# A change to a kernel

A Trainium2 kernel in raw Bass. Each change is traced through the code before it is run; then its result is given, and at the end why.

## The inputs

From the reference program:

~~~python
D_MODEL = 1024
BATCH = 1
SEQ = 512
DEPTH = 2
DEC_BATCH = 1
DEC_SEQ = 256
PAST_LEN = 128
GRID_W = 64
EPS = 1e-6
GLA_HEADS = 4
GLA_KEY_DIM = D_MODEL // 2
GLA_VALUE_DIM = D_MODEL
GLA_DK = GLA_KEY_DIM // GLA_HEADS
GLA_DV = GLA_VALUE_DIM // GLA_HEADS
GATE_RANK = 16
GATE_NORMALIZER = 16.0
GLA_CHUNK = 64
ATT_HEAD_DIM = 64
ATT_Q_HEADS = D_MODEL // ATT_HEAD_DIM
ATT_KV_HEADS = 4
ATT_GROUP = ATT_Q_HEADS // ATT_KV_HEADS
ATT_Q_DIM = ATT_Q_HEADS * ATT_HEAD_DIM
ATT_KV_DIM = ATT_KV_HEADS * ATT_HEAD_DIM
ROPE_AXIS_DIM = ATT_HEAD_DIM // 2
ROPE_THETA = 10000.0
Q_BLOCK = 128
IN_SIZES = (GLA_KEY_DIM, GLA_KEY_DIM, GLA_VALUE_DIM, GATE_RANK, GATE_RANK, GLA_VALUE_DIM,
            ATT_Q_DIM, ATT_KV_DIM, ATT_KV_DIM, ATT_Q_DIM, D_MODEL, D_MODEL)
IN_DIM = sum(IN_SIZES)
kernel_name = 'hybrid_gla_axial_gqa_encoder'
_drawn_inputs = setup_inputs
def setup_inputs(seed: int = 0) -> dict:
    key = jax.random.key(seed)
    ks = jax.random.split(key, 16)
    f32 = jnp.float32
    nrm = lambda k, shape, s: jax.random.normal(k, shape, f32) * s
    return {
        'x_prompt': nrm(ks[0], (BATCH, SEQ, D_MODEL), 1.0),
        'x_sample': nrm(ks[1], (DEC_BATCH, DEC_SEQ, D_MODEL), 1.0),
        'norm_g': 1.0 + nrm(ks[2], (DEPTH, D_MODEL), 0.02),
        'w_in': nrm(ks[3], (DEPTH, D_MODEL, IN_DIM), D_MODEL ** -0.5),
        'w_gate_f': nrm(ks[4], (DEPTH, GATE_RANK, GLA_KEY_DIM), GATE_RANK ** -0.5),
        'b_gate_f': nrm(ks[5], (DEPTH, GLA_KEY_DIM), 0.1),
        'w_gate_b': nrm(ks[6], (DEPTH, GATE_RANK, GLA_KEY_DIM), GATE_RANK ** -0.5),
        'b_gate_b': nrm(ks[7], (DEPTH, GLA_KEY_DIM), 0.1),
        'gla_norm_g': 1.0 + nrm(ks[8], (DEPTH, GLA_DV), 0.02),
        'q_norm_g': 1.0 + nrm(ks[9], (DEPTH, ATT_HEAD_DIM), 0.02),
        'k_norm_g': 1.0 + nrm(ks[10], (DEPTH, ATT_HEAD_DIM), 0.02),
        'w_branch_a': nrm(ks[11], (DEPTH, GLA_VALUE_DIM, D_MODEL), GLA_VALUE_DIM ** -0.5),
        'w_branch_b': nrm(ks[12], (DEPTH, ATT_Q_DIM, D_MODEL), ATT_Q_DIM ** -0.5),
        'w_out': nrm(ks[13], (DEPTH, D_MODEL, D_MODEL), D_MODEL ** -0.5),
        'final_norm_g': 1.0 + nrm(ks[14], (D_MODEL,), 0.02),
    }
def setup_inputs(seed=0):
    import zlib
    import numpy as np
    out = dict(_drawn_inputs(seed))
    spreads = {}
    factors = {'norm_g': 2.878,
     'b_gate_f': 3.768,
     'b_gate_b': 4.066,
     'gla_norm_g': 6.425,
     'q_norm_g': 8.0,
     'k_norm_g': 8.0,
     'final_norm_g': 2.877}
    for name, (base, spread) in spreads.items():
        noise = np.random.default_rng([zlib.crc32(name.encode()), seed]).standard_normal(out[name].shape)
        drawn = base * np.exp(spread * noise) if base else spread * noise
        out[name] = __import__('jax').numpy.asarray(drawn.astype(out[name].dtype))
    for name, factor in factors.items():
        out[name] = (out[name] * factor).astype(out[name].dtype)
    return out
~~~

## The kernel

This version passes the check below. Parts that the changes do not touch are left out, as marked.

~~~python
from contextlib import contextmanager
import numpy as np
import concourse.bass as bass
from concourse import mybir
F32 = mybir.dt.float32
F32R = mybir.dt.float32r
U8 = mybir.dt.uint8
ALU = mybir.AluOpType
ACT = mybir.ActivationFunctionType
AX = mybir.AxisListType
P = 128
D = 1024
# ... lines 13 to 31 left out
GROUP = AH // KVH
GRID_W, ROPE_THETA = 64, 10000.0
UNITS = NTP + 1
# ... lines 35 to 44 left out
BG_BANK = 5
# ... lines 46 to 49 left out
def spread(first, steps, *parts):
    done, at_step = [], 0
    for last, tiles in parts:
        n = last - at_step
        done += [first + -(-(tiles - first) * (i + 1) // n) for i in range(n)]
        at_step, first = last, tiles
    assert len(done) == steps
    return done
def start_steps(block, first, done, blocks):
    return {i: -1 if i * NT < first else next((n for n, d in enumerate(done) if i * NT < d), len(done))
            for i in range(block, block + blocks)}
GLA_FIRST = KT * NT
GLA_STEPS = len(LEVELS) + 1
GLA_GROUPS = 2 * GH + 1
GLA_TURN = GLA_FIRST + BG_TILES
GLA_DONE = spread(GLA_FIRST, GLA_STEPS, (1, GLA_FIRST + 4), (5, GLA_FIRST + KT * NT), (9, GLA_TURN - 6), (GLA_STEPS, GLA_TURN))
# ... lines 66 to 69 left out
ATT_DONE = [[first + sum(tiles[:n + 1]) for n in range(GROUP * UNITS)] for first, tiles in zip(ATT_FIRST, ATT_TILES)]
ATT_DONE = [[u + (u % NT in (1, 5)) for u in done] for done in ATT_DONE]
ATT_PIECE = [done.index(KT * NT) for done in ATT_DONE]
for done, n in zip(ATT_DONE, ATT_PIECE):
    assert done[-1] == BG_TILES - ATT_TAIL and done[n - 1] == KT * NT - 2
Q_SLOT = 0, 1, 2, 0
Q_PARTS = [{3: (0, 1), 6: (2, 3), last: (4, 5)} for last in (11, 8, 8, 8)]
PAIR_END = (1, 3, 4)
ATT_START = [start_steps(0, first, done, BG_BLOCKS) for first, done in zip(ATT_FIRST, ATT_DONE)]
GLA_START = start_steps(GLA_FIRST // NT, GLA_FIRST, GLA_DONE, BG_BLOCKS)
# ... lines 80 to 89 left out
PER_TURN = {
    "sync gla projections": {
        "w_lo_done": 8, "w_used": 8},
    "sync gla background": {
        "w_lo_done": 16, "w_used": 16},
    "sync rope background": {
        "w_lo_done": 8, "w_used": 8},
    "sync attention background": {
# ... lines 98 to 103 left out
    "tensor rope background": {
# ... lines 105 to 124 left out
class Counts:
# ... lines 126 to 131 left out
    def skip(self, name, by):
        self.base.setdefault(name, self.start.get(name, 0))
        self.n[name] = self.n.get(name, 0) + by
# ... lines 135 to 138 left out
    def repeat(self, times, loop):
        per = PER_TURN.get(f"{self.who} {loop}", {})
        with self.eng.Fori(0, times) as i:
# ... lines 142 to 149 left out
            for name in self.n:
                by = self.n[name] - (0 if name in per else n.get(name, 0))
# ... lines 152 to 155 left out
        for name in self.n:
            self.base[name] = base.get(name, self.start.get(name, 0))
            self.n[name] = n.get(name, 0) + times * found.get(name, 0)
# ... lines 159 to 237 left out
        self.q_turned = sem("q_turned")
# ... lines 239 to 250 left out
def trunk(nc, x_prompt, x_sample, norm_g, w_in, w_gate_f, b_gate_f, w_gate_b, b_gate_b, gla_norm_g,
# ... lines 252 to 361 left out
    with nc.Block() as block:
        @block.sync
        def _(sp):
# ... lines 365 to 419 left out
            for layer in range(DEPTH):
# ... lines 421 to 426 left out
                with at.repeat(GH - 1, "gla background") as h:
# ... lines 428 to 438 left out
                with at.repeat(4, "rope background") as i:
                    load_group(w_in, layer, i * BGW + C_ZA, BGW)
                with at.repeat(KVH, "attention background") as g:
# ... lines 442 to 458 left out
        def _(pe):
# ... lines 460 to 478 left out
            def background(start, stop, bank0=BG_BANK, spare=0, turned=0):
                for u in range(start, stop):
                    i, t = divmod(u, NT)
                    k = i % KT
                    if t == 0:
                        pe.wait_ge(s.w_lo_done, at("w_lo_done"))
                    end = t == NT - 1
                    if i == 0:
                        t = (t + turned) % NT
                    if turned and u == NT - turned:
                        pe.wait_ge(s.drained, at.peek("drained", 0))
                    if k == 0 and t % 2 == 0:
                        pe.wait_ge(s.bg_free, at.peek("bg_free", 1 - 3 * spare))
                        at.skip("bg_free", 1)
                    out = ps[:, bank0 * HALF + t * BGW:bank0 * HALF + (t + 1) * BGW]
                    tok = slice(t * P, (t + 1) * P)
                    mm(out, act_hi[:, k, tok], w_hi[:, k % RING, 0:BGW], start=(k == 0 and t % 2 == 0), stop=False, skip_group_check=True)
                    mm(out, act_hi[:, k, tok], w_lo[:, k % RING, 0:BGW], start=False, stop=False, skip_group_check=True)
                    last = mm(out, act_lo[:, k, tok], w_hi[:, k % RING, 0:BGW], start=False, stop=(k == KT - 1), skip_group_check=True)
                    if end:
                        last.then_inc(s.w_used, 1)
# ... lines 500 to 586 left out
                        tok = slice((first + n) * P, (first + n + 1) * P)
                        last = three_passes(bank(b), o_hi[:, k, tok], o_lo[:, k, tok], w_hi[:, i % RING, :],
                                            w_lo[:, i % RING, :], k == 0, k == KT - 1)
                        if k == KT - 1:
                            last.then_inc(s.gemm_ready, 1)
                    (last if k < KT - 1 else pe.drain()).then_inc(s.w_used, 1)
                    turns(i)
                at.skip("drained", 2 * NH)
            def turn_normed(t, half, base, spare=0):
                if half == 0:
                    pe.wait_ge(s.hn_ready, at("hn_ready"))
                turn_step(hn[:, t % NH, half * HALF:(half + 1) * HALF], half, base, spare)
            def gemm_features():
                for k in range(KT):
                    pe.wait_ge(s.w_lo_done, at("w_lo_done"))
                    for b in range(8):
                        if k == 0:
                            pe.wait_ge(s.drained, at.peek("drained", QK1_FREE[b]))
                        col = slice(b // 2 * P, (b // 2 + 1) * P)
                        tok = slice(b % 2 * FH, (b % 2 + 1) * FH)
                        last = three_passes(bank(b, FH), w_hi[:, k % RING, col], w_lo[:, k % RING, col],
                                            act_hi[:, k, tok], act_lo[:, k, tok], k == 0, k == KT - 1)
                        if k == KT - 1:
                            last.then_inc(s.gemm_ready, 1)
                    (last if k < KT - 1 else pe.drain()).then_inc(s.w_used, 1)
                at.skip("drained", 8)
            def turn_step(src, m, base=6, spare=0):
                pe.wait_ge(s.turn_free, at.peek("turn_free", 1 - spare))
                at.skip("turn_free", 1)
                for j in range(4):
                    last = nc.tensor.transpose(ps[:, (base + m % 2) * HALF + j * P:(base + m % 2) * HALF + (j + 1) * P],
                                               src[:, j * P:(j + 1) * P], ident[:])
                last.then_inc(s.turned, 1)
            def half_of(src, half):
                return lambda t: turn_step(src[:, t, half * HALF:(half + 1) * HALF], t)
            def first_gates(d):
                if d == 0:
                    pe.wait_ge(s.gla_fix, at("gla_fix"))
                    pe.wait_ge(s.drained, at.peek("drained", 0))
                else:
                    pe.wait_ge(s.gate_used, at("gate_used"))
                for start, n in ((0, HALF), (HALF, TOK - HALF)):
                    z = Z_BANK * HALF + start
                    last = mm(ps[:, z:z + n], wg_fix[:, d, :], gl_t[:, start:start + n], start=True, stop=True)
                last.then_inc(s.gate_ready, 1)
            def gla_gates():
                pe.wait_ge(s.gla_fix, at("gla_fix"))
                pe.wait_ge(s.o_read, at("o_read"))
                for d, start, n in ((0, 0, HALF), (0, HALF, TOK - HALF), (1, 0, TOK - HALF), (1, TOK - HALF, HALF)):
                    z = 2 * HALF + d * TOK + start
                    last = mm(ps[:, z:z + n], wg_fix[:, d, :], gl_t[:, start:start + n], start=True, stop=True)
                last.then_inc(s.gate_ready, 1)
            def gla_levels(h, done, more):
                for n in range(GLA_STEPS):
                    pe.wait_ge(s.prod_free, at("prod_free"))
                    if n != 1:
                        pe.wait_ge(s.k_ready, at("k_ready"))
                    if n > 0:
                        pe.wait_ge(s.q_ready, at("q_ready"))
                    span = LEVELS[max(n - 1, 0)]
                    if span == 256:
                        for j in range(NTP):
                            i0, of = (2 * P, 0) if j < 2 else (0, 1)
                            last = mm(ps[:, j * 2 * P:(j + 1) * 2 * P], scaled[:, 4, j * P:(j + 1) * P],
                                      scaled[:, of, i0:i0 + 2 * P], start=True, stop=True)
                    elif span == 128:
                        for j in range(NT):
                            i = j ^ 1
                            last = mm(ps[:, j * P:(j + 1) * P], scaled[:, 4, j * P:(j + 1) * P],
                                      scaled[:, j % 2, i * P:(i + 1) * P], start=True, stop=True)
                    else:
                        chunk = QUARTER if span < QUARTER else CHUNK
                        for c in range(0, TOK, chunk):
                            to = c
                            if n == 0:
                                rhs = view(qk_t, h * (2 * TOK) + c, (1, chunk))
                            elif span == CHUNK:
                                to = c ^ CHUNK
                                rhs = scaled[:, c // CHUNK % 2, to:to + chunk]
                            else:
                                rhs = view(scaled, TOK + c, (2 * span, chunk // (2 * span)), (span - TOK, 2), (1, span))
                            last = mm(ps[c % P:c % P + chunk, to:to + chunk], scaled[:, 4, c:c + chunk], rhs, start=True, stop=True)
                    last.then_inc(s.prod, 1)
                    background(done[n - 1] if n else GLA_FIRST, done[n])
                    if more and n == GATE_STEP:
                        gla_gates()
            def gla_values(h):
                pe.wait_ge(s.a_ready, at("a_ready"))
                for i in range(NT):
                    out = ps[:, 2 * HALF + i * GV:2 * HALF + (i + 1) * GV]
                    terms = [(amat[:, i, :], i), (aoff1[:, i ^ 1, :], i ^ 1)]
                    if i < NTP:
                        terms += [(aoff2[:, j, i % 2, :], j) for j in ((2, 3) if i < 2 else (0, 1))]
                    for n, (a, j) in enumerate(terms):
                        last = mm(out, a, view(va, h * GV + j * D, (1, GV)), start=(n == 0), stop=(n == len(terms) - 1))
                last.then_inc(s.gla_o, 1)
            def turn_keys():
                pe.wait_ge(s.k_staged, at("k_staged"))
                for t in range(NT):
                    last = nc.tensor.transpose(ps[:, t * P:(t + 1) * P], view(k_st, t * P, (1, P)), ident[:])
                last.then_inc(s.k_turned, 1)
            def turn_queries(g, pair, tiles, b):
                for t in tiles:
                    col = g * (GROUP * DH) + pair * P
                    last = nc.tensor.transpose(ps[:, b * HALF + (t - tiles[0]) * P:b * HALF + (t - tiles[0] + 1) * P],
                                               q[:, t, col:col + P], ident[:])
                last.then_inc(s.q_turned, 1)
            def attention_group(g):
                def scores(n):
                    h, u = divmod(n, UNITS)
                    out = bank(n % 2)
                    if u < NTP:
                        parts = [(out, u, slice(0, SEQS[0]))]
                    else:
                        parts = [(out[:, i * 256:(i + 1) * 256], NTP + i, slice(SEQS[0], TOK)) for i in range(2)]
                    for o, t, keys in parts:
                        lhs = q_hl[:, Q_SLOT[h], t * P:(t + 1) * P]
# ... lines 704 to 712 stand in the diff
                        place = j if n % UNITS < NTP else j % 2 * 2 + j // 2
                        last = nc.tensor.transpose(bank(pt_bank(n))[:, place * P:(place + 1) * P],
                                                   pr[:, n % 2, j * P:(j + 1) * P], ident[:])
                    last.then_inc(s.pr_turned, 1)
                def values(n):
                    h, u = divmod(n, UNITS)
                    if pairs_before(n) == 0:
                        pe.wait_ge(s.v_ready, at("v_ready"))
                    pe.wait_ge(s.pt_lo_ready, at.peek("pt_lo_ready", 0))
                    pe.wait_ge(s.o_summed, at("o_summed"))
                    nk, key, hi, lo = (4, 0, pt_hi, pt_lo) if u < NTP else (2, NTP, ps_hi, ps_lo)
                    for j in range(nk):
                        both = view(v_hl, (key + j) * 3 * DH + h % 2 * DH, (1, 2 * DH))
                        mm(ps[:, 3 * HALF:3 * HALF + 2 * P], both, hi[:, j, :], start=(j == 0), stop=False)
                        last = mm(ps[:, 3 * HALF:3 * HALF + 2 * P], both, lo[:, j, :], start=False, stop=(j == nk - 1))
                    last.then_inc(s.pv_done, 1)
                done, total = ATT_DONE[g], GROUP * UNITS
                pe.wait_ge(s.q_stack, at("q_stack", 2))
                pe.wait_ge(s.k_stack, at("k_stack", 2))
                for n in range(2):
                    scores(n)
# ... lines 734 to 740 stand in the diff
                        turn_queries(g, 1, Q_PARTS[g][n], pt_bank(n + 1))
                    if n == total - 1 and g + 1 < KVH:
                        turn_keys()
                        pe.wait_ge(s.pt_lo_ready, at.peek("pt_lo_ready", 0))
                        turn_queries(g + 1, 0, range(4), pt_bank(n + 1))
                    if n >= total - 2 and g + 1 == KVH:
                        turn_step(va[:, n - total + 2, 0:HALF], n - total + 2, 0)
                    if n > 0 and (n - 1) % UNITS in PAIR_END:
                        values(n - 1)
                    gate_background(done[n - 1] if n else ATT_FIRST[g], done[n])
                    at.skip("pt_lo_ready", 1)
                if g + 1 < KVH:
                    gate_background(done[-1], done[-1] + 4)
                    values(total - 1)
                    turn_queries(g + 1, 0, range(4, NT), pt_bank(total + 1))
                    gate_background(done[-1] + 4, BG_TILES)
                    return
                for t in range(2, NT):
                    gate_background(done[-1] + 2 * t - 4, done[-1] + 2 * t - 2)
                    if t == 3:
                        values(total - 1)
                    turn_step(va[:, t, 0:HALF], t, 0)
                gate_background(done[-1] + 2 * NT - 4, BG_TILES)
            def after_attention(t):
                if t == 0:
                    pe.wait_ge(s.turn_free, at.peek("turn_free", 2))
                if t == 3:
                    pe.wait_ge(s.o_summed, at.peek("o_summed", 1))
            def va_second(t):
                if t == 0:
                    pe.wait_ge(s.bg_free, at.peek("bg_free", 3))
                half_of(va, 1)(t)
            pe.sem_inc(s.w_used, RING)
            pe.wait_ge(s.ident_in, at("ident_in", 16))
            for t in range(NH):
                for half in range(2):
                    turn_normed(t, half, FIRST_BANKS[t], 2 if t > 0 else 0)
            for layer in range(DEPTH):
                gemm_gates(0, GL_BANKS[0])
                def second_half(k):
                    if H1_TURN <= k < H1_TURN + NH:
                        for half in range(2):
                            turn_normed(NH + k - H1_TURN, half, 2)
                gemm_features_half(0, QK0_BANKS[0], 7, second_half)
                gemm_gates(1, GL_BANKS[1])
                gemm_features_half(1, QK0_BANKS[1], 7, lambda k: None)
                gemm_features()
                for d in range(2):
                    def gates_at(k, d=d):
                        if k == Z_AT[d]:
                            first_gates(d)
                    gemm_tokens(lambda k, t: act_hi[:, k, t * P:(t + 1) * P], lambda k, t: act_lo[:, k, t * P:(t + 1) * P], after=gates_at)
                phase_end(pe, at, s.pe_phase, free=True)
                pe.wait_ge(s.gate_used, at("gate_used"))
                at.skip("o_read", 1)
                background(0, GLA_FIRST, turned=2)
                for h in range(GH - 1):
                    gla_levels(h, GLA_DONE, True)
                    pe.wait_ge(s.gate_used, at("gate_used", 2))
                    gla_values(h)
                gla_levels(GH - 1, GLA_DONE, False)
                gla_values(GH - 1)
                phase_end(pe, at, s.pe_phase, free=True)
                background(0, KT * NT)
                pe.wait_ge(s.o_read, at.peek("o_read", 2))
                pe.sem_inc(s.passed, 1)
                with at.repeat(ROPE_GROUPS // 2, "rope background"):
                    background(0, KT * NT, BG_BANK - 3, spare=1)
                    background(0, KT * NT, spare=1)
                phase_end(pe, at, s.pe_phase, free=True)
                pe.wait_ge(s.rot2_free, at("rot2_free", 3 * NT))
                pe.wait_ge(s.bg_free, at.peek("bg_free", 0))
                turn_queries(0, 0, range(4), pt_bank(0))
                turn_queries(0, 0, range(4, NT), pt_bank(1))
                gate_background(0, 8)
                turn_keys()
                gate_background(8, 18)
                for g in range(KVH):
                    attention_group(g)
                o_parts = (lambda k, at0, n: o_hi[:, k, at0:at0 + n]), (lambda k, at0, n: o_lo[:, k, at0:at0 + n])
# ... lines 821 to 834 left out
        def _(act):
# ... lines 836 to 989 left out
            def attention_group(g):
# ... lines 991 to 1034 left out
                total = GROUP * UNITS
                exp_scores(0)
                splits_at(-1)
                for n in range(total):
                    if n + 1 < total:
                        exp_scores(n + 1)
                    copy_pt(n)
                    if n in Q_PARTS[g]:
                        high_queries(1, Q_PARTS[g][n], pt_bank(n + 1))
                    if n > 0 and (n - 1) % UNITS in PAIR_END:
                        copy_low(n - 1)
                    if n == total - 1 and g + 1 < KVH:
                        high_keys()
                        high_queries(0, range(4), pt_bank(n + 1))
                    if n >= total - 2 and g + 1 == KVH:
                        turn_hi(o_hi, n - total + 2, n - total + 2, 0, 0)
                    for b in {ATT_PIECE[g]: (0, 1), ATT_PIECE[g] + 1: (2,)}.get(n, ()):
                        piece(0, b)
                    splits_at(n)
                ahead = [i for i in range(BG_BLOCKS) if ATT_START[g][i] == total] if g + 1 == KVH else []
# ... lines 1055 to 1057 left out
                copy_low(total - 1)
                if g + 1 < KVH:
                    high_queries(0, range(4, NT), pt_bank(total + 1))
                    splits_at(total)
# ... lines 1062 to 1087 left out
            for layer in range(DEPTH):
# ... lines 1089 to 1124 left out
                for i in range(GLA_FIRST // NT):
# ... lines 1126 to 1245 left out
        def _(pool):
# ... lines 1247 to 1321 left out
            for layer in range(DEPTH):
# ... lines 1323 to 1332 left out
                for i in range(GLA_FIRST // NT):
# ... lines 1334 to 1362 left out
        def _(dve):
# ... lines 1364 to 1594 left out
            def attention_group(g):
# ... lines 1596 to 1615 left out
                total = GROUP * UNITS
                for n in range(2):
                    row_max(n)
                for n in range(total):
                    if n + 2 < total:
                        row_max(n + 2)
                    lower_part(n)
                    if n in Q_PARTS[g]:
                        low_queries(1, Q_PARTS[g][n], pt_bank(n + 1))
                    if n > 0 and (n - 1) % UNITS in PAIR_END:
                        sum_parts(n - 1)
                    if n == total - 1 and g + 1 < KVH:
                        low_keys()
                        low_queries(0, range(4), pt_bank(n + 1))
                    if n >= total - 2 and g + 1 == KVH:
                        turn_lo(o_hi, o_lo, [(n - total + 2, n - total + 2)], 0, 0)
                if g + 1 == KVH:
                    turn_lo(o_hi, o_lo, [(2, 2)], 0, 0)
                sum_parts(total - 1)
# ... lines 1635 to 1637 left out
                if g + 1 < KVH:
                    low_queries(0, range(4, NT), pt_bank(total + 1))
# ... lines 1640 to 1770 left out
~~~

## The check

Each version is built for the chip and then run in the instruction-level simulator with its race detector on. The run must end, and the outputs must be finite and agree with the reference within bounds. A version can fail by a data race, a semaphore race, a deadlock, NaN or inf, wrong values, a read of memory that it has not written, or a refusal by the build. The simulator fills memory that was never written with NaN and refuses most reads of bytes that still belong to an earlier tile.

## Change 1, to the kernel above

~~~diff
--- before.py
+++ after.py
@@ -704,9 +704,13 @@
                         mm(o, lhs, k_hh[:, keys], start=True, stop=False)
                         last = mm(o, lhs, k_ll[:, keys], start=False, stop=True)
                     last.then_inc(s.score, 1)
+                def scores_ahead(n):
+                    return Q_PARTS[g].get(n - 1, (4, 5)) != (4, 5)
                 def turn_p(n):
                     pe.wait_ge(s.exp_done, at("exp_done"))
                     pe.wait_ge(s.pt_lo_ready, at.peek("pt_lo_ready", -1))
+                    if scores_ahead(n):
+                        scores(n + 2)
                     if n - 1 in Q_PARTS[g]:
                         pe.wait_ge(s.q_stack, at("q_stack"))
                     for j in range(4):
@@ -734,7 +738,7 @@
                 gate_background(18 if g == 0 else 0, ATT_FIRST[g])
                 for n in range(total):
                     turn_p(n)
-                    if n + 2 < total:
+                    if n + 2 < total and not scores_ahead(n):
                         scores(n + 2)
                     if n in Q_PARTS[g]:
                         pe.wait_ge(s.pt_lo_ready, at.peek("pt_lo_ready", 0))
~~~

### Trace

1. Hunk one adds `scores_ahead(n)` and, inside `turn_p(n)`, calls `scores(n + 2)` after the `exp_done` and `pt_lo_ready` waits but before the optional `q_stack` wait and the four transposes. It touches PSUM banks 0/1, `q_hl`, `k_hh`, `k_ll` and `score`. Hunk two skips the old call where the early one was made.

2. For which n is the call moved? `Q_PARTS` is `{3: (0, 1), 6: (2, 3), last: (4, 5)}`, with last 11 for g=0 and 8 otherwise. n=0 looks up -1, gets the default `(4, 5)`, and is false. n=4 gets (0,1) and is true; n=7 gets (2,3) and is true. n=12 (or 9) gets (4,5) and is false. So `scores(6)` and `scores(9)` move in every group. Both are below total = 4 * 5 = 20. Each unit's scores are still issued once, in order 0..19, so `score` ends with the same count.

3. Do the counters shift? `scores` calls neither `at(...)` nor a wait, so `exp_done`, `pt_lo_ready` and `q_stack` are asked for in the old sequence with the old values. The increments of `score` still come from PE matmuls in unchanged relative order. No new semaphore race appears.

4. Does `scores(6)` need the stack it no longer waits for? divmod(6, 5) = (1, 1), giving `Q_SLOT[1]` = 1, tile 1. divmod(9, 5) = (1, 4), giving slot 1, tiles 4 and 5. Slot 1 belongs to pair 0, and the initial `pe.wait_ge(s.q_stack, at("q_stack", 2))` covers it. The stacks pending at n=4 and n=7 are pair 1, heads 2 and 3, in slots 2 and 0. `scores(10)`, the first reader of slot 2, is issued at n=8, after the waits in `turn_p(4)` and `turn_p(7)`. For g=0, tiles 4,5 of slot 2 are first read by `scores(14)`, issued at n=12 after that step's wait, since n=12 is not ahead. For g>0 the wait is in `turn_p(9)`. Operands are ready.

5. Could the pending stack write the slot 1 bytes being read? Its writers are left out. The old order read slot 1 tile 1 after the tiles (0,1) stack, and slot 1 tiles 4,5 after the (2,3) stack, still expecting pair 0 data. A stack that overwrote them would have broken the old version, so those bytes are stable across it.

6. Is the destination bank free? `scores(6)` writes bank 0, last holding unit 4; `scores(9)` writes bank 1, last holding unit 7. The `exp_done` wait for n stands before the new call, and the exponential needs the row maximum, so both readings of that bank precede it. This is the wait that protected it before.

7. Can the bank collide with the query transpose still being read from `pt_bank(n + 1)` of the previous step? That is `pt_bank(4)` or `pt_bank(7)`. The old code put `scores(n + 2)` directly after the transposes into `pt_bank(n)`, with no wait for `copy_pt(n)`; if that bank were n % 2, the transposed result would have been overwritten. It is a different bank. `values` uses bank 3 and background starts at bank 5. The skill's PSUM page makes collisions a matter of bank and quadrant, and these are separate banks.

8. The old order also implied that a completed `score` for n+2 meant the transposes of n had read `pr[:, n % 2]`. Is that lost edge needed? Unit 6 and unit 4 share `pr` slot 0; 9 and 7 share slot 1. ScalarE runs `exp_scores(n + 1)` then `copy_pt(n)`, so `exp_scores(6)` is in iteration 5, after `copy_pt(4)`. `copy_pt(4)` consumes the transposes' output, published by `last.then_inc(s.pr_turned, 1)`. Its body is left out, but the copy must wait for that result, so `pr` slot 0 has been read before it is rewritten. The same holds for 9 and 7.

9. VectorE can start `row_max(6)` earlier, in its iteration 4 ahead of `lower_part(4)`. Its statistics for unit 4 were consumed before `exp_done` 4, which precedes `scores(6)`. Its body is not shown; no printed line makes it write something the transposes read.

10. Can a cycle form? VectorE does `low_queries` for n=3 in iteration 3, before `row_max(6)`. The PE wait on `q_stack` therefore never needed `scores(6)`, and issuing the scores sooner removes a dependency without adding any. The 128-wide transposes still wait for `q_stack` before overwriting the query bank.

11. Weighing: no fault was found. The riskiest effect is the early `score` release letting the exponential reuse `pr[:, n % 2]`; ScalarE's order, `copy_pt(n)` before `exp_scores(n + 2)`, closes it. The remaining doubt lies in the unseen bodies of `row_max` and `exp_scores`. The forecast is that the version passes.

Verdict before the run: it passes the check (chance of passing: 88 in 100).

### Result

The version passed the check.

## Why change 1 passed

A near version failed with a data race:

~~~text
RaceCondition: Single-core race (core 0)
WRITE(q_hl_88) without proper synchronization with prior op READ(q_hl_88) which is PE instruction #3845, but this WRITE is only synchronized with PE instructions through #3831.
Prior Instruction I-5493 :  PE Matmult out=[dt.float32@ps_set:[[4096, 128], [1, 256]]] in=[dt.float32r@k_ll_86_set+512:[[768, 128], [1, 256]], dt.float32r@q_hl_88_set+2048:[[2304, 128], [1, 128]]] start_tensor_calc=False stop_tensor_calc=True tile_size=(128, 128) tile_position=(0, 0) 
[cut]
~~~

From that version to this one:

~~~diff
--- before.py
+++ after.py
@@ -668,7 +668,7 @@
                             last = mm(ps[c % P:c % P + chunk, to:to + chunk], scaled[:, 4, c:c + chunk], rhs, start=True, stop=True)
                     last.then_inc(s.prod, 1)
+                    background(done[n - 1] if n else GLA_FIRST, done[n])
                     if more and n == GATE_STEP:
                         gla_gates()
-                    background(done[n - 1] if n else GLA_FIRST, done[n])
             def gla_values(h):
                 pe.wait_ge(s.a_ready, at("a_ready"))
@@ -705,9 +705,12 @@
                         last = mm(o, lhs, k_ll[:, keys], start=False, stop=True)
                     last.then_inc(s.score, 1)
+                def scores_ahead(n):
+                    return Q_PARTS[g].get(n - 1, (4, 5)) != (4, 5)
                 def turn_p(n):
                     pe.wait_ge(s.exp_done, at("exp_done"))
                     pe.wait_ge(s.pt_lo_ready, at.peek("pt_lo_ready", -1))
+                    if scores_ahead(n):
+                        scores(n + 2)
                     if n - 1 in Q_PARTS[g]:
-                        scores(n + 2)
                         pe.wait_ge(s.q_stack, at("q_stack"))
                     for j in range(4):
@@ -736,5 +739,5 @@
                 for n in range(total):
                     turn_p(n)
-                    if n + 2 < total and n - 1 not in Q_PARTS[g]:
+                    if n + 2 < total and not scores_ahead(n):
                         scores(n + 2)
                     if n in Q_PARTS[g]:
~~~

The move could most easily have broken at g=0, n=12. The pending `q_stack` there covers tiles (4, 5) of pair 1, and `scores(14)` is head 2, unit 4, whose parts read slot 2, tiles 4 and 5. `return Q_PARTS[g].get(n - 1, (4, 5)) != (4, 5)` makes that step false, so `scores(14)` stays after `pe.wait_ge(s.q_stack, at("q_stack"))`. Only `scores(6)` and `scores(9)` move, and both read slot 1, which the initial `at("q_stack", 2)` covers.

The near version called `scores(n + 2)` before the wait whenever `n - 1 in Q_PARTS[g]`, n=12 included. Its message shows a matmul reading `k_ll` at +512, 256 keys wide, and `q_hl` at +2048. With 768 columns a slot, 2048 = 2 * 768 + 4 * 128: slot 2, tile 4, the first part of `scores(14)`. The WRITE is ordered only with PE through #3831, while the READ is #3845. The writer is not named; likely it is the stacking of those queries. The read then came before the data it needed, not merely beside a harmless write. For g>0 the last part is awaited at n=9, where `scores(11)` reads slot 2, tile 1, already stacked. The rule comes from the code and the message: a query read must follow the wait for its own tiles.

The trace in hindsight. The forecast was right. Step 4 decided it: it places `scores(14)` at n=12 after the wait for tiles (4, 5), and finds that the two moved calls read slot 1. The near version's race is this hazard with that order reversed. Step 5 inferred from the older order that the unseen stack writers spare slot 1. Step 8 rested on the left-out body of `copy_pt`, step 9 on that of `row_max`, and step 7 on an unprinted `pt_bank`. The pass settles these doubts for the simulator's race detector; the chip is not run.

To carry over. When a read is hoisted above a wait only on some loop trips, work out for each trip, and for each group whose schedule differs, which slot and tile the hoisted call reads and which the skipped wait delivers. Check the last part separately, since there the two can coincide.
